# A change to a kernel

A Trainium2 kernel in raw Bass. Each change is traced through the code before it is run; then its result is given, and at the end why.

## The inputs

From the reference program:

~~~python
D_MODEL = 1024
BATCH = 1
SEQ = 1024
DEPTH = 1
RET_HEADS = 4
RET_DK = 128
RET_DV = 128
RET_CHUNK = 128
RET_W = RET_HEADS * RET_DK
RET_VW = RET_HEADS * RET_DV
ATT_Q_HEADS = 8
ATT_KV_HEADS = 2
ATT_HD = 64
ATT_QW = ATT_Q_HEADS * ATT_HD
ATT_KVW = ATT_KV_HEADS * ATT_HD
WINDOW = 128
ATT_BLOCK = 128
ROPE_THETA = 10000.0
D_FF = 2752
EPS = 1e-6
IN_SIZES = (RET_W, RET_W, RET_VW, RET_VW, ATT_QW, ATT_KVW, ATT_KVW, D_MODEL, D_MODEL)
IN_COLS = sum(IN_SIZES)
IN_SPLITS = tuple(int(v) for v in np.cumsum(IN_SIZES)[:-1])
kernel_name = "hybrid_retention_swa_macaron_block"
_drawn_inputs = setup_inputs
def setup_inputs(seed: int = 0) -> dict:
    key = jax.random.key(seed)
    ks = jax.random.split(key, 20)
    def w(k, shape, fan_in):
        return jax.random.normal(k, shape, jnp.float32) * (fan_in ** -0.5)
    def gain(k, n):
        return 1.0 + 0.02 * jax.random.normal(k, (DEPTH, n), jnp.float32)
    base_decay = np.log(-np.log(1.0 - 2.0 ** (-5.0 - np.arange(RET_HEADS)))).astype(np.float32)
    x = jax.random.normal(ks[0], (BATCH, SEQ, D_MODEL), jnp.float32)
    return {
        "x": x,
        "norm_ffn1": gain(ks[1], D_MODEL),
        "ffn1_w_in": w(ks[2], (DEPTH, D_MODEL, 2 * D_FF), D_MODEL),
        "ffn1_w_out": w(ks[3], (DEPTH, D_FF, D_MODEL), D_FF),
        "norm_mix": gain(ks[4], D_MODEL),
        "w_in": w(ks[5], (DEPTH, D_MODEL, IN_COLS), D_MODEL),
        "ret_decay_fwd": jnp.asarray(base_decay)[None] + 0.05 * jax.random.normal(ks[6], (DEPTH, RET_HEADS), jnp.float32),
        "ret_decay_bwd": jnp.asarray(base_decay)[None] + 0.05 * jax.random.normal(ks[7], (DEPTH, RET_HEADS), jnp.float32),
        "ret_gn_gain": gain(ks[8], RET_VW),
        "w_ret_out": w(ks[9], (DEPTH, RET_VW, D_MODEL), RET_VW),
        "att_sink": 0.5 * jax.random.normal(ks[10], (DEPTH, ATT_Q_HEADS), jnp.float32),
        "w_att_out": w(ks[11], (DEPTH, ATT_QW, D_MODEL), ATT_QW),
        "w_out": w(ks[12], (DEPTH, D_MODEL, D_MODEL), D_MODEL),
        "norm_ffn2": gain(ks[13], D_MODEL),
        "ffn2_w_in": w(ks[14], (DEPTH, D_MODEL, 2 * D_FF), D_MODEL),
        "ffn2_w_out": w(ks[15], (DEPTH, D_FF, D_MODEL), D_FF),
        "norm_final": 1.0 + 0.02 * jax.random.normal(ks[16], (D_MODEL,), jnp.float32),
    }
def setup_inputs(seed=0):
    import zlib
    import numpy as np
    out = dict(_drawn_inputs(seed))
    spreads = {}
    factors = {'norm_ffn1': 5.513,
     'norm_mix': 4.344,
     'ret_gn_gain': 24.035,
     'att_sink': 8.0,
     'norm_ffn2': 20.06,
     'norm_final': 8.167}
    for name, (base, spread) in spreads.items():
        noise = np.random.default_rng([zlib.crc32(name.encode()), seed]).standard_normal(out[name].shape)
        drawn = base * np.exp(spread * noise) if base else spread * noise
        out[name] = __import__('jax').numpy.asarray(drawn.astype(out[name].dtype))
    for name, factor in factors.items():
        out[name] = (out[name] * factor).astype(out[name].dtype)
    return out
~~~

## The kernel

This version passes the check below. Parts that the changes do not touch are left out, as marked.

~~~python
from contextlib import ExitStack
import numpy as np
import concourse.bass as bass
from concourse import mybir
F32 = mybir.dt.float32
F32R = mybir.dt.float32r
BF16 = mybir.dt.bfloat16
ALU = mybir.AluOpType
ACT = mybir.ActivationFunctionType
AX = mybir.AxisListType
P = 128
TOK = 1024
HALF = 512
# ... lines 14 to 17 left out
FB = FF // P
# ... lines 19 to 29 left out
NPROD = 7
T1, T2, T3, T4 = range(4)
NP = FB
NQ = (FB + 1) // 2
MO = (0, 1, 2, 3)
MO_LAST = (0, 3, 1, 2)
CHUNKS = (((0, 1), (0, 1)), ((2, 3), (2, 3)), ((4, 5), (0, 1)), ((6, 7), (2, 3)), ((8, 9, 10), (0, 1, 2)))
LASTC = len(CHUNKS) - 1
DORDER = (MO, MO, MO, MO, MO_LAST)
NS = 4 * len(CHUNKS)
NSPLIT = NPROD * (len(CHUNKS) + 1)
XO = (0, 4, 1, 5, 2, 6, 3, 7)
XL = (0, 4, 3, 7, 1, 5, 2, 6)
XK = (7, 3, 0, 1, 4, 5, 2, 6)
ADDS = KT - 3
ACC_AT = (0, 0, ADDS, ADDS + KT)
# ... lines 46 to 52 stand in the diff
U_ATT = U_RET + RH * RET_UNITS
U_GATE = U_ATT + QA + 2
U_MERGE = U_GATE + KT
U_OUT = U_MERGE + KT
U_TAIL2 = U_OUT + KT
KB = 1024
AT_X = 16512
# ... lines 60 to 63 left out
AT_W = AT_BLO + 32 * KB
# ... lines 65 to 74 left out
def block_program(nc, xT, wstream, win, wout, wodd, mats, grids, cols, params, rope, band, outT, x_spill, gate_spill,
                  b_spill):
    with ExitStack() as ctx:
# ... lines 78 to 124 left out
        WB = NPROD * 3 * P * 4
        hi2 = [at(f"hi2{b}", [P, NPROD, 3, P], F32R, offset=AT_W + 2 * b * WB) for b in range(2)]
        lo2 = [at(f"lo2{b}", [P, NPROD, 3, P], F32R, offset=AT_W + (2 * b + 1) * WB) for b in range(2)]
        third_at = [at(f"third{b}", [P, NPROD, 3, P], F32, offset=AT_W + (2 + b) * WB) for b in range(2)]
        st_w = at("st_w", [P, NPROD, 2, P], F32, offset=AT_W + 32 * KB)
# ... lines 130 to 216 left out
        traw, thi, tlo = sem("traw"), sem("thi"), sem("tlo")
# ... lines 218 to 223 left out
        craw = sem("craw")
        b_stored = [sem(f"b_stored{r}") for r in range(NPROD)]
# ... lines 226 to 264 left out
        def f32(a):
            return a.bitcast(F32)
# ... lines 267 to 280 left out
        COMBO_AT = (b11, b21, t2_at, t1_at, t3_at, b22, t4_at)
        def was_stored(Q, r, after):
            return of_tiles(Q, 16, 16 * SEED + 16 * after)
        def combined(Q, n):
            return of_tiles(Q, 4, SEED + n)
        def moving(t, a, r, ks):
            k4 = slice(ks.start + K4, ks.stop + K4)
            return (a[:, ks, L], a[:, k4, L], t[:, T2, ks, :], t[:, T1, ks, :], t[:, T3, ks, :], a[:, k4, R],
                    t[:, T4, ks, :])[r]
        def slots(c, late=False):
# ... lines 291 to 297 stand in the diff
            return LAST_PRODUCTS if s == NS - 1 else range(NPROD)
        def reads_of(s):
            return (1, 3, 4, 5, 2, 6, 7) if s == 0 else (1, 4, 3, 6, 5, 2, 7) if s == NS - 1 else (1, 3, 2, 4, 5, 6, 7)
        def product_count(f, s, r):
            return NPROD * (NS * f + s) + products_of(s).index(r) + 1
        def read_count(f, s, n):
            return NPROD * (NS * f + s) + reads_of(s).index(n) + 1
# ... lines 305 to 315 stand in the diff
        def raw_weights(s):
            if s == 0:
                return ((0, 2, st_w[:, 0:4, :, :], st_w[:, 4:NPROD, :, :]),)
            if s == 1:
                return ((0, 2, st_x1[:, :, :, :], st_x2[:, 0:3, :, :]),)
            if s == 2:
                return ((0, 2, raw_t4[:, :, :, :], raw_t3[:, 0:3, :, :]),)
            if s == 3:
                return ((0, 2, st_x2[:, :, :, :], raw_t1[:, 0:3, :, :]),)
            if s < NS - 2:
                h = 2 * (s % 2)
                parts = ((0, 2, b12_hi[:, :, 1, h:h + 2, :], b12_lo[:, 0:3, 1, h:h + 2, :]),)
                if s >= NS - 4:
                    third = third_at[s % 2][:, :, 2:3, :]
                    parts += ((2, 3, third[:, 0:4, :, :], third[:, 4:NPROD, :, :]),)
                return parts
            if s == NS - 2:
                return ((0, 3, t3_hi[:, :, 3, 0:3, :], t3_lo[:, 0:3, 3, 0:3, :]),)
            return ((0, 3, b12_hi[:, :, 1, 0:3, :], b12_lo[:, 0:3, 1, 0:3, :]),)
        def weights_in(f, s):
            return 32 * ((NS // 2 + 1) * f + s // 2 + (2 if s >= NS - 4 else 1))
        def sums_before(f, s):
            return 4 * ((NS + 2) * f + s + min(max(s - (NS - 4), 0), 2))
        @block.sync
        def _(sp):
            def load_w(n, parity, first=False):
                if not first:
                    sp.wait_ge(wlo_done, n - 1)
                sp.dma_start(stage[:, parity, :, :],
                             wstream[bass.ds(n, 1), :, :].rearrange("o p (k j) -> (o p) k j", k=KT)
                             ).then_inc(w_loaded[parity], 16)
            def load_x(m):
# ... lines 348 to 354 left out
            def store(q, r):
                sp.dma_start(b_spill[bass.ds(of_tiles(q, 1, 0), 1), r, :, :].rearrange("q p n -> (q p) n"), COMBO_AT[r]
                             ).then_inc(b_stored[r], 16)
            def store_first(f, q):
# ... lines 359 to 363 left out
                sp.wait_ge(craw, combined((q[0], q[1] + NQ * f), 1))
# ... lines 365 to 370 left out
            def store_combos(f, q):
                for n, r in ((2, 4), (3, 2), (4, 6)):
                    sp.wait_ge(craw, combined((q[0], q[1] + NQ * f), n))
                    store(q, r)
            def store_rest(f, q):
                store_products(f, q)
                store_combos(f, q)
            def pair_in(f, J, q, odd, second=True, first=True):
                if second:
                    sp.wait_ge(lo1, of_pair(J, 4, 4))
                    load_wb(of_pair(J, 1, 1))
                if odd:
                    store_rest(f, q)
                else:
                    store_first(f, q)
                if first:
                    sp.wait_ge(lo1, of_pair(J, 4, 6))
                    load_wa(of_pair(J, 1, 2))
            def reload_x(f, m):
                sp.dma_start(x[:, m, :], (xT if f == 0 else x_spill)[m, :, :]).then_inc(x_loaded[m], 16)
            def load_raw(f, c, r, late=False):
                qs = CHUNKS[c][0][2:] if late else CHUNKS[c][0][:2]
                sp.wait_ge(b_stored[r], 16 * SEED + 16 * (NQ * f + qs[-1] + 1))
                sp.dma_start(f32(moving(t_lo, a_lo, r, slots(c, late))),
                             b_spill[qs[0]:qs[-1] + 1, r, :, :].rearrange("q p n -> p q n")).then_inc(raw_loaded[r], 16)
            def ffn(f):
# ... lines 397 to 409 left out
                with sp.Fori(0, NP // 2 - 2) as i:
                    pair_in(f, (i, J0 + 2), (i, 1), False)
                    pair_in(f, (i, J0 + 3), (i, 1), True)
                sp.wait_ge(tlo, 4 * (f + 1))
                for m in (0, 4, 5):
                    reload_x(f, m)
                pair_in(f, (None, J0 + NP - 3), (None, NQ - 2), False)
                pair_in(f, (None, J0 + NP - 2), (None, NQ - 2), True, first=False)
                last = J0 + NP
                for r in range(NPROD):
                    sp.wait_ge(prod1, NPROD * (last - 1) + r + 1)
                    load_raw(f, 0, r)
                    if r == 2:
                        store_first(f, (None, NQ - 1))
                    if r == 3:
                        sp.wait_ge(c11_done, last)
# ... lines 426 to 428 left out
                    load_raw(f, 1, r)
                store_products(f, (None, NQ - 1))
                for m in (2, 6):
                    reload_x(f, m)
                sp.wait_ge(lo2_done, 2 * S0 + 3)
                reload_x(f, 3)
# ... lines 435 to 441 stand in the diff
                    sp.wait_ge(prod2, NPROD * (S0 + 4 * (c - 1)))
                    for r in range(NPROD):
                        sp.wait_ge(khi, nth_split(f, c - 1, r))
                        load_raw(f, c, r)
                for r in range(NPROD):
                    sp.wait_ge(khi, nth_split(f, LASTC, r))
                    sp.wait_ge(prod2, NPROD * (S0 + 4 * LASTC - 1) + r + 1)
                    load_raw(f, LASTC, r, late=True)
# ... lines 450 to 465 left out
            with sp.Fori(2, (U_OUT + 1) // 2) as i:
# ... lines 467 to 487 left out
        def _(pe):
# ... lines 489 to 497 left out
            def pass3(out_banks, k_range, parity, mhi, mlo, rows=None, ready=None, between=None):
                last = None
                w3 = (w_hi[:, parity, :, :], w_lo[:, parity, :, :])
                for k in k_range:
# ... lines 502 to 504 left out
                    last = k_step(out_banks, k, w3, mhi, mlo, r, k == k_range[0], k == k_range[-1])
                    if between is not None:
                        between(k)
                return last
# ... lines 509 to 535 left out
            def spread(nth, bank, chunks=range(CH)):
                pe.wait_ge(rinv_done, nth)
# ... lines 538 to 555 left out
            def weights2(b, r):
                return (lambda n: hi2[b][:, r, n, :]), (lambda n: lo2[b][:, r, n, :])
            def product1(J, set_at, r, ready=None, ks=range(K4)):
# ... lines 559 to 561 left out
                elif r == 2:
                    pe.wait_ge(lo1, of_pair(J, 4, 2))
                    pe.wait_ge(p1_copied, of_pair(J, 1, 1))
                elif r == 4:
                    pe.wait_ge(lo1, of_pair(J, 4, 3))
                    pe.wait_ge(u2_copied, of_pair(J, 1, 1))
                elif r == 5:
                    pe.wait_ge(p5_copied, of_pair(J, 1, 1))
                elif r == 6:
                    pe.wait_ge(lo1, of_pair(J, 4, 4))
                    pe.wait_ge(c22_done, of_pair(J, 1, 1))
                if ready is not None:
                    pe.wait_ge(tlo, ready)
                product(set_at + BANK_OF[r], r, ks, weights1(r), OPENS[r]).then_inc(prod1, 1)
            def pair_in(J, set_at):
                for r in range(NPROD):
                    product1(J, set_at, r)
            def pair_out(f, s):
                b, S, c = s % 2, NS * f + s, s // 4
                set_at = 3 * (1 - b)
                for r in products_of(s):
# ... lines 583 to 588 left out
                    elif r == (5 if s == NS - 1 else 4):
# ... lines 590 to 592 left out
                    elif r >= 4:
                        pe.wait_ge(xacc, read_count(f, s, r - 1))
                    def ready(n):
                        if s % 4 == 0 and n != 1:
                            pe.wait_ge(klo, nth_split(f, c, r, late=n == 2))
# ... lines 598 to 630 left out
            def ffn(f):
# ... lines 632 to 658 left out
                pair_in((None, NP * f + 1), 3)
                with pe.Fori(0, NP // 2 - 1) as i:
                    pair_in((i, NP * f + 2), 0)
                    pair_in((i, NP * f + 3), 3)
                pair_in((None, NP * f + NP - 1), 0)
# ... lines 664 to 679 left out
            unit(U_RET, U_RET % 2, 2 * (U_RET % 2), a_hi, a_lo, lambda k: pe.wait_ge(alo_done, KT + XK.index(k) + 1), k_range=XK)
# ... lines 681 to 727 left out
            with pe.Fori(1, RH) as h:
# ... lines 729 to 761 left out
            def attention_block(i, n, parity, before):
# ... lines 763 to 767 left out
                if before is None:
                    pe.wait_ge(evac, U_GATE)
                def slip(k):
                    if before is not None and 1 <= k <= 3:
                        turn_p(before, 1, k - 1)
                    if before is None and k == 0:
                        turn(kc2, 6, va_turned)
                pass3((0, None), range(KT), parity, a_hi, a_lo, between=slip).then_inc(half_done, 1)
                if before is not None:
                    values(before)
# ... lines 778 to 801 left out
            with pe.Fori(0, KT // 2) as i:
# ... lines 803 to 811 left out
            with pe.Fori(0, KT // 2) as i:
# ... lines 813 to 821 left out
        def _(act):
# ... lines 823 to 829 left out
            def high(p, m):
                act.activation(a_hi[:, m, :], x[:, m, :], ACT.Copy, scale=gain[p][:, m:m + 1]).then_inc(ahi_done, 1)
            def root(total, to=slice(0, CH)):
                act.activation(std[:, to], total, ACT.Sqrt, bias=eps_col, scale=1.0 / D).then_inc(std_done, 1)
            def spread_out(nth, bank):
                act.wait_ge(spread_done, nth)
# ... lines 836 to 886 left out
            def load_w2(f, s):
                kt = kt_of(s)
                src = (wout[4 * (LASTC * f) + s, :, :] if kt == 2 else wodd[4 * f + s % 4, :, :])
                src = src.rearrange("p (s k n) -> p s k n", s=4, k=kt)
                for k0, k1, g0, g1 in raw_weights(s):
                    act.dma_start(g0[:, 0:2, :, :], src[:, 0:2, k0:k1, :]).then_inc(w2_loaded[s % 2], 16)
                    act.dma_start(g1[:, 0:3:2, :, :], src[:, 2:4, k0:k1, :]).then_inc(w2_loaded[s % 2], 16)
            def high2(f, s):
                b, S = s % 2, NS * f + s
                parts = raw_weights(s)
                act.wait_ge(w2_loaded[b], weights_in(f, s))
                if s == 0:
                    act.wait_ge(prod1, NPROD * (NP * f + NP - 1) + 4)
                elif s == 1:
                    act.wait_ge(prod1, NPROD * NP * (f + 1))
                else:
                    act.wait_ge(prod2, NPROD * (S - 1))
                for g, (lo, hi) in enumerate(((0, 4), (4, NPROD))):
                    for n, (k0, k1, *src) in enumerate(parts):
                        act.wait_ge(comb2, sums_before(f, s) + 4 * n + 3 + g)
                        h = act.activation(hi2[b][:, lo:hi, k0:k1, :], src[g], ACT.Copy)
                    h.then_inc(hi2_done, 1)
            def combo_high(f, c, r, late=False):
                ks = slots(c, late)
                act.wait_ge(raw_loaded[r], 16 * ((LASTC + 2) * f + c + (2 if late else 1)))
                if c == 1 and r in (3, 4, 6):
                    act.wait_ge(lo2_done, 2 * (NS * f + (4 if r == 3 else 3)))
                act.activation(moving(t_hi, a_hi, r, ks), f32(moving(t_lo, a_lo, r, ks)), ACT.Copy).then_inc(khi, 1)
            def pair_in(J, set_at):
                late_weights(J)
                silu_first(J)
                copy_p1(J, set_at)
                copy_u2(J, set_at)
                next_weights(J, 0)
                copy_p5(J, set_at)
                next_weights(J, 1)
                silu_second(J)
            def last_pair_in(f, J, set_at):
                late_weights(J)
                silu_first(J)
# ... lines 927 to 945 stand in the diff
                act.dma_start(x_spill[m, :, :], x[:, m, :]).then_inc(x_spilled, 16)
            def square2(f, t):
                m = XL[t]
                act.wait_ge(xacc, NPROD * (NS * f + NS - 4 + t // 2) + (6 if t % 2 == 0 else 7))
                if f == 0:
                    spill(m)
                if t >= 4:
                    act.wait_ge(acc_done, ACC_AT[2 * f + 1] + 1)
                act.activation(sq2[t % 4], two(x[:, m, :]), ACT.Square).then_inc(sq_done, 1)
            def half_square(f, n):
                u, h = HALF_SQ[n]
                m = XL[KT - 2 + u]
# ... lines 958 to 963 stand in the diff
                def stored_all():
                    for r in range(NPROD):
                        act.wait_ge(b_stored[r], 16 * SEED + 16 * NQ * (f + 1))
                act.wait_ge(lo2_done, 2 * (S0 + 2))
                load_w2(f, 3)
                for s in range(2, NS - 1):
# ... lines 970 to 984 stand in the diff
                    elif s < NS - 2:
                        if s == 4:
                            high2(f, s)
                        act.wait_ge(lo2_done, 2 * (S0 + s + 1))
                        load_w2(f, s + 2)
                act.wait_ge(lo2_done, 2 * (S0 + NS - 1))
                for t in range(4):
                    square2(f, t)
                high2(f, NS - 1)
                if f == 0:
                    high(1, XK[0])
                    act.wait_ge(lo2_done, 2 * NS)
                    high(1, XK[1])
                for t in range(4, 6):
                    square2(f, t)
                if f == 0:
                    act.wait_ge(prod2, end - NPROD + 1)
                    for j in range(2, 4):
                        high(1, XK[j])
# ... lines 1004 to 1009 left out
                else:
                    act.wait_ge(prod2, end - 1)
                    for j in range(4, 6):
                        high(1, XK[j])
                for n in range(2, 4):
                    half_square(f, n)
                    if f == 0:
                        spill(XL[4 + n])
                        high(1, XK[4 + n])
# ... lines 1019 to 1023 left out
            def ffn(f):
# ... lines 1025 to 1055 left out
                act.wait_ge(tlo, 4 * f + 3)
# ... lines 1057 to 1069 left out
                silu_first(J1)
                copy_p1(J1, 3)
                next_weights(J1, 0)
                copy_u2(J1, 3)
                act.wait_ge(tail_step, 3 * f + 1)
                act.wait_ge(evac, U_TAIL2 * f + 1)
                act.activation(raw[0][0:64, :, :], tail_in[0:64, :, :], ACT.Silu).then_inc(tail_step, 1)
# ... lines 1077 to 1082 stand in the diff
                last_pair_in(f, (None, NP * f + NP - 1), 0)
                ffn_out(f)
            act.dma_start(par[:, :], params).then_inc(par_loaded, 16)
            act.dma_start(col[:, :], cols).then_inc(const_loaded, 16)
            act.dma_start(mat[:, :, :], mats).then_inc(const_loaded, 16)
            act.wait_ge(w_loaded[1], 16)
            act.activation(tw_hi[:, :, :], stage[:, 1, :, :], ACT.Copy).then_inc(whi_done, 1)
            act.wait_ge(par_loaded, 16)
            for t, m in enumerate(XO):
                act.wait_ge(x_loaded[m], 16)
                high(0, m)
# ... lines 1094 to 1112 left out
            def retention_head(h, last=False):
# ... lines 1114 to 1131 left out
                if last:
# ... lines 1133 to 1148 left out
            with act.Fori(0, RH - 1) as h:
                retention_head(h)
            retention_head(RH - 1, last=True)
# ... lines 1152 to 1175 left out
            def attention_block(i, n, b, before):
                split(n + 1, (U_GATE + b + 1) % 2)
                if before is not None:
                    evac_pT(before, 1)
# ... lines 1180 to 1183 left out
                if before is not None:
                    store_gate(before, n - 1, 1 - b)
                    output(before)
# ... lines 1187 to 1190 left out
            with act.Fori(1, CH // 2) as it:
# ... lines 1192 to 1207 left out
            def merge_step(i, b, last=False):
                act.wait_ge(gate_back[b], 32 * i + 32)
                act.activation(gate_in[:, b, :, :], gate_in[:, b, :, :], ACT.Sigmoid).then_inc(sig_done, 1)
                if not last:
# ... lines 1212 to 1219 left out
            with act.Fori(0, KT // 2 - 1) as i:
                for b in range(2):
                    merge_step(i, b)
                    load_gates(2 * i + (2 + b), b)
            for b in range(2):
                merge_step(KT // 2 - 1, b, last=b == 1)
            for j, m in enumerate(XO):
                n = U_OUT + j
# ... lines 1228 to 1236 stand in the diff
            def recip(nth, to=slice(0, CH)):
                dve.wait_ge(std_done, nth)
                dve.reciprocal(rinv[:, to], std[:, to]).then_inc(rinv_done, 1)
            def total(bank, n, to=slice(0, CH)):
                src = ps[:, bank, 0:n * CH].rearrange("p (m t) -> p t m", t=CH)
                dve.tensor_reduce(rinv[:, to], src[:, to, :], AX.X, ALU.add).then_inc(total_done, 1)
            def a_low_half(p, m, t, h):
                part = (L, R)[h]
                dve.wait_ge(ahi_done, t + 1)
                low = dve.scalar_tensor_tensor(out=a_lo[:, m, part], in0=x[:, m, part], scalar=gain[p][:, m:m + 1],
                                               in1=f32(a_hi[:, m, part]), op0=ALU.mult, op1=ALU.subtract)
                if h == 1:
                    low.then_inc(alo_done, 1)
            def a_low(p, m, t):
                dve.wait_ge(ahi_done, t + 1)
                dve.scalar_tensor_tensor(out=a_lo[:, m, :], in0=x[:, m, :], scalar=gain[p][:, m:m + 1],
                                         in1=f32(a_hi[:, m, :]), op0=ALU.mult, op1=ALU.subtract).then_inc(alo_done, 1)
# ... lines 1254 to 1267 left out
            def t_raw(f, k, which, after):
# ... lines 1269 to 1276 left out
                out, first, by, second, op = {
                    T1 + 1: (x[:, k, L], x[:, k, L], ng, x[:, k, R], ALU.add),
                    T2 + 1: (x[:, k4, R], x[:, k4, R], g4, x[:, k, L], ALU.subtract),
                    T3 + 1: (x[:, k, R], x[:, k4, R], g4, x[:, k, R], ALU.subtract),
                    T4 + 1: (x[:, k4, L], x[:, k4, L], g4, x[:, k4, R], ALU.subtract)}[which]
                dve.scalar_tensor_tensor(out=out, in0=first, scalar=by, in1=second, op0=ALU.mult, op1=op).then_inc(traw, 1)
            def t_low(f, t, nth):
                src = {T1: x[:, 0:K4, L], T2: x[:, K4:KT, R], T3: x[:, 0:K4, R], T4: x[:, K4:KT, L]}[t]
                dve.wait_ge(thi, 4 * f + nth)
                dve.tensor_tensor(t_lo[:, t, :, :], src, f32(t_hi[:, t, :, :]), ALU.subtract).then_inc(tlo, 1)
            def low1(J, g):
                lo, hi = GROUP1[g]
                dve.wait_ge(hi1, of_pair(J, 4, g + 1))
                dve.tensor_tensor(slots1(lo_a, lo_b, lo, hi), staged(lo, hi), f32(slots1(hi_a, hi_b, lo, hi)),
                                  ALU.subtract).then_inc(lo1, 1)
            def weight_sums(J):
                a11, a12 = st_a[:, 0, :], st_a[:, 1, :]
                s2, s1, a21, s4, a22 = (st_b[:, j, :] for j in range(5))
                dve.wait_ge(wa_loaded, of_pair(J, 16, 16))
                dve.wait_ge(wb_loaded, of_pair(J, 16, 16))
                dve.tensor_tensor(s1, a21, a22, ALU.add).then_inc(comb1, 1)
                dve.wait_ge(comb1, of_pair(J, 4, 1))
                dve.tensor_tensor(a21, a11, a21, ALU.subtract).then_inc(comb1, 1)
                dve.tensor_tensor(s2, s1, a11, ALU.subtract).then_inc(comb1, 1)
                dve.wait_ge(comb1, of_pair(J, 4, 3))
                dve.tensor_tensor(s4, a12, s2, ALU.subtract).then_inc(comb1, 1)
# ... lines 1303 to 1320 left out
            def product_left(J, to, Q):
                dve.wait_ge(sr1_done, of_pair(J, 1, 1))
                dve.wait_ge(c11_done, of_pair(J, 1, 1))
                dve.wait_ge(b_stored[0 if to == 0 else 1], was_stored(Q, 0, 0))
                dve.wait_ge(craw, combined(Q, 0))
                dve.tensor_tensor(b11 if to == 0 else b21, ub[:, L], gb[:, L], ALU.mult).then_inc(b1_done, 1)
            def product_right(J, to, Q):
                dve.wait_ge(sr2_done, of_pair(J, 1, 1))
                dve.wait_ge(c12_done, of_pair(J, 1, 1))
                if to == 1:
                    dve.wait_ge(b_stored[5], was_stored(Q, 5, 0))
                dve.wait_ge(craw, combined(Q, 0))
                dve.tensor_tensor(b12 if to == 0 else b22, ub[:, R], gb[:, R], ALU.mult).then_inc(b2_done, 1)
            def combo_low(f, c, r, late=False):
                ks = slots(c, late)
                dve.wait_ge(khi, nth_split(f, c, r, late))
                lo = moving(t_lo, a_lo, r, ks)
                dve.tensor_tensor(lo, f32(lo), f32(moving(t_hi, a_hi, r, ks)), ALU.subtract).then_inc(klo, 1)
            def pair_in(J, before, set_at, odd, Q):
                nxt = (J[0], J[1] + 1)
                c21(before, 3 - set_at)
                low1(J, 2)
                low1(J, 3)
                product_left(before, 1 if odd else 0, Q)
                c11(J, set_at)
                weight_sums(nxt)
                low1(nxt, 0)
                c22(J, set_at)
                low1(nxt, 1)
                c12(J, set_at)
                product_right(J, 0 if odd else 1, (Q[0], Q[1] + 1) if odd else Q)
            def last_pair_in(f, J, before, set_at, Q):
                c21(before, 3 - set_at)
                low1(J, 2)
                low1(J, 3)
                product_left(before, 0, Q)
                c11(J, set_at)
                for r in range(2):
# ... lines 1359 to 1365 stand in the diff
                combo_low(f, 0, 3)
                c21(J, set_at)
            def add_read(f, s, n, bank, m, part):
                dve.wait_ge(prod2, product_count(f, s, n - 1))
                if n in (2, 5, 6):
                    dve.wait_ge(xacc, read_count(f, s, {2: 1, 5: 4, 6: 3}[n]))
# ... lines 1372 to 1385 left out
            def add_squares(f, k):
                n = ACC_AT[2 * f + 1] + k
                dve.wait_ge(sq_done, SQ_AT[2 * f + 1] + k + 2)
                if k == 0:
                    dve.tensor_tensor(two(rstd[:, :]), sq2[0], sq2[1], ALU.add).then_inc(acc_done, 1)
                else:
                    dve.wait_ge(acc_done, n)
                    dve.tensor_tensor(two(rstd[:, :]), two(rstd[:, :]), sq2[(k + 1) % 4], ALU.add).then_inc(acc_done, 1)
            def second_combo(Q):
                dve.wait_ge(craw, combined(Q, 1))
                dve.wait_ge(b_stored[4], was_stored(Q, 4, 0))
                dve.tensor_tensor(t3_at, b22, b12, ALU.subtract).then_inc(craw, 1)
                dve.wait_ge(b_stored[2], was_stored(Q, 2, 0))
                dve.tensor_tensor(t2_at, b22, t1_at, ALU.subtract).then_inc(craw, 1)
            def third_combo(Q):
                dve.wait_ge(craw, combined(Q, 3))
                dve.wait_ge(b_stored[6], was_stored(Q, 6, 0))
                dve.tensor_tensor(t4_at, b21, t2_at, ALU.subtract).then_inc(craw, 1)
            def ffn_out(f):
                J, Q = (None, NP * f + NP - 1), (None, NQ * f + NQ - 1)
# ... lines 1406 to 1416 stand in the diff
                                product_left(J, 1, Q)
                        if s == 1 and n == 1:
                            dve.wait_ge(b2_done, NP * (f + 1))
                            second_combo(Q)
                        if s == 1 and n == 2:
                            dve.wait_ge(b1_done, NP * (f + 1))
                            third_combo(Q)
                        if n in split_at(s):
                            combo_low(f, s // 4 + 1, split_at(s)[n])
                        for r in late_split_at(s).get(n, ()):
# ... lines 1427 to 1434 stand in the diff
                            a_low_half(1, XK[(n - 4) // 2], KT + (n - 4) // 2, n % 2)
                        if f == 0 and s == NS - 1 and n in (3, 6, 5, 2):
                            j, h = {3: (2, 0), 6: (2, 1), 5: (3, 0), 2: (3, 1)}[n]
                            a_low_half(1, XK[j], KT + j, h)
                        if f == 1 and s == NS - 1 and n == 2:
                            dve.wait_ge(sums_done, 4)
# ... lines 1441 to 1446 left out
            def ffn(f):
                J0, Q0 = (None, NP * f), (None, NQ * f)
# ... lines 1449 to 1474 left out
                weight_sums(nxt)
# ... lines 1476 to 1490 left out
                second = (None, NP * f + 2)
                weight_sums(second)
                dve.wait_ge(tail_step, 3 * f + 3)
                dve.tensor_tensor(raw[0][0:64, :, :], raw[0][0:64, :, :], tail_up[0:64, :, :], ALU.mult).then_inc(tail_b, 1)
                low1(second, 0)
                c22(nxt, 3)
                low1(second, 1)
                c12(nxt, 3)
                dve.wait_ge(tail_b, f + 1)
                dve.wait_ge(b_stored[3], was_stored(Q0, 3, 0))
                dve.tensor_tensor(t1_at, b12, b11, ALU.subtract).then_inc(craw, 1)
# ... lines 1502 to 1505 left out
                product_right(nxt, 0, (None, NQ * f + 1))
                with dve.Fori(0, NP // 2 - 1) as i:
                    pair_in((i, NP * f + 2), (i, NP * f + 1), 0, False, (i, NQ * f + 1))
                    pair_in((i, NP * f + 3), (i, NP * f + 2), 3, True, (i, NQ * f + 1))
                last = NP * f + NP - 1
                last_pair_in(f, (None, last), (None, last - 1), 0, (None, NQ * f + NQ - 1))
# ... lines 1512 to 1516 left out
            for t, m in enumerate(XO):
                a_low(0, m, t)
                if t % 2 == 1:
# ... lines 1520 to 1522 left out
                    if t == 3:
                        weight_sums((None, 0))
# ... lines 1525 to 1562 left out
            def retention_head(h, last=False):
# ... lines 1564 to 1601 left out
                dve.tensor_tensor(y_lo[:, :], slot(6), f32(y_hi[:, :]), ALU.subtract).then_inc(ylo_done, 1)
# ... lines 1603 to 1606 left out
                dve.tensor_tensor(sq_lo[:, :], k_b[:, :], f32(sq_hi[:, :]), ALU.subtract).then_inc(sqlo_done, 1)
                n, bank = at_unit(6)
                if last:
# ... lines 1610 to 1624 left out
            with dve.Fori(0, RH - 1) as h:
                retention_head(h)
            retention_head(RH - 1, last=True)
# ... lines 1628 to 1649 left out
            def maxima(i, kv):
# ... lines 1651 to 1662 left out
                dve.tensor_tensor(snk[:, :], own, m8[:, :], ALU.subtract).then_inc(m_done, 1)
# ... lines 1664 to 1688 left out
            with dve.Fori(1, CH // 2) as it:
# ... lines 1690 to 1692 left out
            for t in range(2 * RH):
                src = y_ret[:, t, :] if t < RH else y_att[:, t - RH, :]
                dve.wait_ge(ahi_done, 2 * KT + t + 1)
                dve.tensor_tensor(a_lo[:, t, :], src, f32(a_hi[:, t, :]), ALU.subtract).then_inc(alo_done, 1)
            dve.memset(rstd[:, :], 0.0).then_inc(acc_zero, 1)
            with dve.Fori(0, KT // 2) as i:
                for b in range(2):
# ... lines 1700 to 1711 left out
                    dve.tensor_tensor(tile(b_lo, 2 * i + b), merged[:, :], f32(tile(b_hi, 2 * i + b)),
                                      ALU.subtract).then_inc(blo_done, 1)
            for j, m in enumerate(XO):
                n = U_OUT + j
                dve.wait_ge(x_back, 16 * (j + 1 + SEED))
                dve.wait_ge(unit_done, n + 1)
                dve.tensor_tensor(x[:, m, :], slot(4 + 2 * (n % 2)), x[:, m, :], ALU.add).then_inc(evac, 1)
                a_low(2, m, 3 * KT + j)
# ... lines 1720 to 1732 stand in the diff
                                         op0=ALU.mult, op1=ALU.mult).then_inc(out_done, 1)
            dve.wait_ge(spread_done, 4)
            for m in range(KT):
                scale_half(m, R, 5)
                if m == 3:
                    dve.wait_ge(sums_done, 5)
                    total(6, 3, slice(0, 4))
                elif m == 5:
# ... lines 1741 to 1745 left out
        def _(pool):
            def split(n, parity):
                pool.wait_ge(whi_done, n + 1)
                pool.tensor_tensor(w_lo[:, parity, :, :], stage[:, parity, :, :], f32(w_hi[:, parity, :, :]),
                                   ALU.subtract).then_inc(wlo_done, 1)
# ... lines 1751 to 1755 left out
            def scale_first(J):
                pool.wait_ge(silu1_done, of_pair(J, 1, 1))
                pool.tensor_tensor(gb[:, L], gb[:, L], rstd[:, L], ALU.mult).then_inc(sr1_done, 1)
            def scale_second(J):
                pool.wait_ge(c22_done, of_pair(J, 1, 1))
                pool.tensor_tensor(gb[:, R], gb[:, R], rstd[:, R], ALU.mult).then_inc(g2_scaled, 1)
                pool.wait_ge(silu2_done, of_pair(J, 1, 1))
                pool.tensor_tensor(gb[:, R], gb[:, R], rstd[:, R], ALU.mult).then_inc(sr2_done, 1)
            def first_combo(Q):
                pool.wait_ge(b_stored[3], was_stored(Q, 3, 0))
                pool.tensor_tensor(t1_at, b12, b11, ALU.subtract).then_inc(craw, 1)
            def rest_combos(J, Q):
                pool.wait_ge(b2_done, of_pair(J, 1, 0))
                pool.wait_ge(craw, combined(Q, 1))
                pool.wait_ge(b_stored[4], was_stored(Q, 4, 0))
                pool.tensor_tensor(t3_at, b22, b12, ALU.subtract).then_inc(craw, 1)
                pool.wait_ge(b_stored[2], was_stored(Q, 2, 0))
                pool.tensor_tensor(t2_at, b22, t1_at, ALU.subtract).then_inc(craw, 1)
                pool.wait_ge(b1_done, of_pair(J, 1, 0))
                pool.wait_ge(craw, combined(Q, 3))
                pool.wait_ge(b_stored[6], was_stored(Q, 6, 0))
                pool.tensor_tensor(t4_at, b21, t2_at, ALU.subtract).then_inc(craw, 1)
            def combos(J, odd, Q):
                if odd:
                    rest_combos(J, Q)
                else:
                    pool.wait_ge(b1_done, of_pair(J, 1, 0))
                    pool.wait_ge(b2_done, of_pair(J, 1, 0))
                    first_combo(Q)
            def pair_in(J, before, odd, Q):
                scale_first(before)
                combos(J, odd, Q)
                scale_second(J)
            def weight_sums2(f, s):
                pool.wait_ge(w2_loaded[s % 2], weights_in(f, s))
                for n, (k0, k1, g0, g1) in enumerate(raw_weights(s)):
                    at = sums_before(f, s) + 4 * n
                    a11, a12, s2, s1 = (g0[:, j, :, :] for j in range(4))
                    a21, s4, a22 = (g1[:, j, :, :] for j in range(3))
                    pool.tensor_tensor(s1, a21, a22, ALU.add).then_inc(comb2, 1)
                    pool.wait_ge(comb2, at + 1)
                    pool.tensor_tensor(a21, a11, a21, ALU.subtract).then_inc(comb2, 1)
                    pool.tensor_tensor(s2, s1, a11, ALU.subtract).then_inc(comb2, 1)
                    pool.wait_ge(comb2, at + 3)
                    pool.tensor_tensor(s4, a12, s2, ALU.subtract).then_inc(comb2, 1)
            def low2(f, s, g):
                b, S = s % 2, NS * f + s
                lo, hi = ((0, 4), (4, NPROD))[g]
                pool.wait_ge(hi2_done, 2 * S + g + 1)
                if s == 0:
                    pool.wait_ge(prod1, NPROD * (NP * f + NP - 1) + 5)
                    pool.wait_ge(lo2_done, 2 * S + 1)
                elif s == 1 and g == 0:
                    pool.wait_ge(lo2_done, 2 * S)
                for k0, k1, *src in raw_weights(s):
                    if k0 > 0:
                        pool.wait_ge(comb2, sums_before(f, s) + 8)
                    low = pool.tensor_tensor(lo2[b][:, lo:hi, k0:k1, :], src[g], f32(hi2[b][:, lo:hi, k0:k1, :]), ALU.subtract)
                low.then_inc(lo2_done, 1)
            def ffn(f):
                J0, Q0 = (None, NP * f), (None, NQ * f)
                pool.wait_ge(unit_done, U_TAIL2 * f + 1)
                pool.memset(raw[0], 0.0).then_inc(tail_step, 1)
                pool.wait_ge(rstd_done, 2 * f + 1)
# ... lines 1820 to 1837 stand in the diff
                    low2(f, s, 0)
                    low2(f, s, 1)
                if f == 0:
                    pool.wait_ge(whi_done, U_RET + 1)
                    pool.tensor_tensor(w_lo[:, 1, :, :], stage[:, 0, :, :], f32(w_hi[:, 1, :, :]), ALU.subtract
                                       ).then_inc(wlo_done, 1)
            pool.wait_ge(whi_done, 1)
            pool.tensor_tensor(tw_lo[:, :, :], stage[:, 1, :, :], f32(tw_hi[:, :, :]), ALU.subtract).then_inc(wlo_done, 1)
            for s in (exp_done, half_evac, yatt_done, pT_done, p_turned, pv_done, s_done, p_done, blo_done, craw):
                pool.sem_inc(s, SEED)
            for s in (*gate_spilled, x_back, *b_stored):
# ... lines 1849 to 1851 left out
            with pool.Fori(0, RH) as h:
# ... lines 1853 to 1866 left out
            with pool.Fori(0, CH // 2) as it:
# ... lines 1868 to 1879 left out
            with pool.Fori(0, KT // 2) as i:
# ... lines 1881 to 1908 left out
def kernel(**inputs):
# ... lines 1910 to 1963 left out
    b_spill = nc.dram_tensor("b_spill", [NQ, NPROD, P, HALF], F32).ap()
    block_program(nc, *aps, out, x_spill, gate_spill, b_spill)
    r = run_bass_kernel_spmd(nc, [arrays], core_ids=[0])
    return np.ascontiguousarray(r.results[0]["outT"].reshape(D, TOK).T)[None]
~~~

## The check

Each version is built for the chip and then run in the instruction-level simulator with its race detector on. The run must end, and the outputs must be finite and agree with the reference within bounds. A version can fail by a data race, a semaphore race, a deadlock, NaN or inf, wrong values, a read of memory that it has not written, or a refusal by the build. The simulator fills memory that was never written with NaN and refuses most reads of bytes that still belong to an earlier tile.

## Change 1, to the kernel above

~~~diff
--- before.py
+++ after.py
@@ -46,7 +46,9 @@
 SQ_AT = (0, KT, 2 * KT - 2, 3 * KT - 2)
 HALF_SQ = ((0, 1), (1, 1), (0, 0), (1, 0))
 LAST_PRODUCTS = (0, 3, 2, 5, 4, 1, 6)
-KLO1 = (0, 1, 2, 5, 4, 6, 3)
+SPLITS = ([(0, r, False) for r in range(NPROD)] + [(1, r, False) for r in (0, 1, 2, 5, 4, 6, 3)]
+          + [(c, r, False) for c in range(2, LASTC) for r in range(NPROD)] + [(LASTC, r, False) for r in range(6)]
+          + [(LASTC, 0, True), (LASTC, 1, True), (LASTC, 6, False)] + [(LASTC, r, True) for r in range(2, NPROD)])
 U_TAIL1 = 0
 U_RET = 1
 RET_UNITS = 6
@@ -291,7 +293,7 @@
             ks = CHUNKS[c][1]
             return slice(2, 3) if late else slice(ks[0], ks[0] + 2)
         def nth_split(f, c, r, late=False):
-            return NSPLIT * f + NPROD * (c + 1 if late else c) + (KLO1.index(r) if c == 1 else r) + 1
+            return NSPLIT * f + SPLITS.index((c, r, late)) + 1
         def kt_of(s):
             return len(CHUNKS[s // 4][0])
         def products_of(s):
@@ -305,11 +307,13 @@
         def split_at(s):
             if s >= NS - 4:
                 return {}
+            if s == NS - 5:
+                return {1: 5, 7: 6}
             if s < 4:
                 return ({}, {5: 0}, {1: 1, 5: 2, 6: 5}, {1: 4, 5: 6, 6: 3})[s]
             return ({5: 0}, {1: 1, 5: 2}, {1: 3, 5: 4}, {1: 5, 5: 6})[s % 4]
         def late_split_at(s):
-            return {NS - 5: {6: (0,), 7: (1,)}, NS - 4: {1: (2, 3), 3: (4,), 2: (5,), 4: (6,)}}.get(s, {})
+            return {NS - 5: {5: (0,), 6: (1,)}, NS - 4: {1: (2, 3), 3: (4,), 4: (5,), 5: (6,)}}.get(s, {})
         def highs_before(s):
             rs = [r for n, r in split_at(s - 1).items() if n != 1]
             return rs + [r for n, r in split_at(s).items() if n == 1]
@@ -435,7 +439,6 @@
                 for r in range(4, NPROD):
                     sp.wait_ge(khi, nth_split(f, 0, r))
                     load_raw(f, 1, r)
-                store_combos(f, (None, NQ - 1))
                 sp.wait_ge(lo2_done, 2 * (S0 + 3) + 1)
                 reload_x(f, 7)
                 for c in range(2, LASTC + 1):
@@ -927,19 +930,17 @@
                 copy_p1(J, set_at)
                 act.wait_ge(lo1, 4 * NP * (f + 1))
                 load_w2(f, 0)
-                load_w2(f, 1)
                 combo_high(f, 0, 0)
                 copy_u2(J, set_at)
                 combo_high(f, 0, 1)
                 copy_p5(J, set_at)
                 high2(f, 0)
-                combo_high(f, 0, 2)
-                combo_high(f, 0, 3)
+                for r in range(2, 5):
+                    combo_high(f, 0, r)
                 silu_second(J)
-                combo_high(f, 0, 4)
+                high2(f, 1)
                 combo_high(f, 0, 5)
                 silu_first((None, NP * (f + 1)))
-                high2(f, 1)
                 load_w2(f, 2)
                 combo_high(f, 0, 6)
             def spill(m):
@@ -958,6 +959,10 @@
                 act.wait_ge(xacc, NPROD * (NS * f + NS - 1) + 4 + n)
                 act.wait_ge(acc_done, ACC_AT[2 * f + 1] + 2 + u)
                 act.activation(sq2[2 + u][:, h, :], x[:, m, (L, R)[h]], ACT.Square).then_inc(sq_half, 1)
+            def store_combos(f, q):
+                for n, r in ((2, 4), (3, 2), (4, 6)):
+                    act.wait_ge(craw, combined((q[0], q[1] + NQ * f), n))
+                    act.dma_start(b_spill[q[1], r, :, :], COMBO_AT[r]).then_inc(b_stored[r], 16)
             def ffn_out(f):
                 S0 = NS * f
                 end = NPROD * NS * (f + 1)
@@ -970,15 +975,19 @@
                     c = (s - 1) // 4 + 1
                     if s != 4:
                         high2(f, s)
+                    if s == NS - 4:
+                        for r in range(2):
+                            combo_high(f, LASTC, r, late=True)
                     for r in highs_before(s):
                         combo_high(f, c, r)
                     if s == 2:
+                        store_combos(f, (None, NQ - 1))
+                    elif s == 3:
                         stored_all()
                         load_w2(f, 4)
-                    elif s == 3:
                         load_w2(f, 5)
                     elif s == NS - 4:
-                        for r in range(NPROD):
+                        for r in range(2, NPROD):
                             combo_high(f, LASTC, r, late=True)
                         act.wait_ge(prod2, NPROD * (S0 + s))
                         load_w2(f, s + 2)
@@ -1077,6 +1086,8 @@
                 copy_p5(J1, 3)
                 next_weights(J1, 1)
                 silu_second(J1)
+                act.wait_ge(tlo, 4 * (f + 1))
+                load_w2(f, 1)
                 with act.Fori(0, NP // 2 - 1) as i:
                     pair_in((i, NP * f + 2), 0)
                     pair_in((i, NP * f + 3), 3)
@@ -1228,9 +1239,9 @@
                 split(n + 1, (n + 1) % 2)
                 act.wait_ge(evac, n + 1)
                 act.dma_start(x_spill[m, :, :], x[:, m, :]).then_inc(x_spilled, 16)
+                high(2, m)
                 act.wait_ge(acc_done, ACC_AT[2] + j - 1)
                 act.activation((gs, sg)[j % 2][:, :], x[:, m, :], ACT.Square).then_inc(sq_done, 1)
-                high(2, m)
             ffn(1)
         @block.vector
         def _(dve):
@@ -1359,7 +1370,7 @@
                     combo_low(f, 0, r)
                 c22(J, set_at)
                 dve.wait_ge(hi2_done, 2 * NS * f + 1)
-                dve.tensor_tensor(lo2[0][:, 0:4, 0:2, :], st_w[:, 0:4, :, :], f32(hi2[0][:, 0:4, 0:2, :]), ALU.subtract
+                dve.tensor_tensor(lo2[0][:, 0:4, 0:2, :], raw_weights(0)[0][2], f32(hi2[0][:, 0:4, 0:2, :]), ALU.subtract
                                   ).then_inc(lo2_done, 1)
                 combo_low(f, 0, 2)
                 c12(J, set_at)
@@ -1406,11 +1417,8 @@
                 for s in range(NS):
                     def extra(n):
                         if s == 0:
-                            if n == 1:
-                                combo_low(f, 0, 4)
-                                combo_low(f, 0, 5)
-                            elif n == 4:
-                                combo_low(f, 0, 6)
+                            if n in (1, 3, 5):
+                                combo_low(f, 0, {1: 4, 3: 5, 5: 6}[n])
                             elif n == 2:
                                 product_right(J, 1, Q)
                             elif n == 7:
@@ -1427,8 +1435,8 @@
                             combo_low(f, LASTC, r, late=True)
                         if s == NS - 3 and n == 6:
                             add_squares(f, 0)
-                        elif s == NS - 2 and n in (1, 2):
-                            add_squares(f, n)
+                        elif s == NS - 2 and n in (1, 7):
+                            add_squares(f, 1 if n == 1 else 2)
                         elif s == NS - 1 and n in (1, 4):
                             add_squares(f, 3 if n == 1 else 4)
                         if f == 0 and s == NS - 2 and n >= 4:
@@ -1720,13 +1728,13 @@
                 if j % 2 == 1:
                     k = j // 2
                     if k == K4 - 1:
-                        weight_sums((None, NP))
                         low1((None, NP), 0)
                     dve.wait_ge(sq_done, SQ_AT[2] + j + 1)
                     dve.wait_ge(x_spilled, 16 * (KT + j + 1))
                     dve.wait_ge(alo_done, 3 * KT + j + 1)
                     for which, after in ((0, 0), (T1 + 1, 1), (T3 + 1, 2), (T2 + 1, 3), (T4 + 1, 4)):
                         t_raw(1, k, which, 5 * k + after if after else 0)
+            weight_sums((None, NP))
             ffn(1)
             def scale_half(m, part, bank):
                 dve.scalar_tensor_tensor(out=x[:, m, part], in0=x[:, m, part], scalar=gain[3][:, m:m + 1], in1=ps[:, bank, :],
@@ -1820,18 +1828,23 @@
                 scale_second(J0)
                 scale_first(J0)
                 scale_second((None, NP * f + 1))
-                with pool.Fori(0, NP // 2 - 1) as i:
+                with pool.Fori(0, NP // 2 - 2) as i:
                     pair_in((i, NP * f + 2), (i, NP * f + 1), False, (i, NQ * f + 1))
                     pair_in((i, NP * f + 3), (i, NP * f + 2), True, (i, NQ * f + 1))
-                last, Q = (None, NP * f + NP - 1), (None, NQ * f + NQ - 1)
-                scale_first((None, NP * f + NP - 2))
+                last, Q, before = (None, NP * f + NP - 1), (None, NQ * f + NQ - 1), (None, NQ * f + NQ - 2)
+                third, second = (None, NP * f + NP - 3), (None, NP * f + NP - 2)
+                pair_in(third, (None, NP * f + NP - 4), False, before)
+                scale_first(third)
+                combos(second, True, before)
+                weight_sums2(f, 1)
+                scale_second(second)
+                scale_first(second)
                 combos(last, False, Q)
                 weight_sums2(f, 0)
-                weight_sums2(f, 1)
+                low2(f, 0, 1)
                 scale_second(last)
-                low2(f, 0, 1)
+                low2(f, 1, 0)
                 scale_first(last)
-                low2(f, 1, 0)
                 low2(f, 1, 1)
                 for s in range(2, NS):
                     weight_sums2(f, s)
~~~

### Trace

1. Hunks in order.
- `KLO1` becomes `SPLITS`, a list of 42 entries, and `nth_split` indexes it (semaphores khi and klo).
- `split_at` and `late_split_at` change for s = NS-5 = 15 and s = 16.
- SP loses `store_combos` for the last Q. Act gains it at s == 2 (b_spill, b_stored[4], [2], [6]).
- Act `last_pair_in`: `load_w2(f, 1)` leaves, and `high2(f, 1)` and the combo highs move.
- Act loop: late highs 0 and 1 come before `highs_before(16)`. `stored_all` and `load_w2(f, 4)` move to s == 3.
- Act `ffn`: `load_w2(f, 1)` now comes before the pair loop, after tlo (st_x1, st_x2).
- Act output loop: `high(2, m)` goes before the Square.
- DVE: `st_w[:, 0:4]` is written as `raw_weights(0)[0][2]`; `extra` and `add_squares` positions move; `weight_sums((None, NP))` goes after the loop.
- Pool: one loop trip is peeled, `weight_sums2(f, 1)` moves ahead of `weight_sums2(f, 0)`, and low2 calls move.

2. Constants. FF = 2752 gives FB = 21, so NP = 21 and NQ = 11. CHUNKS has 5 entries, so LASTC = 4, NS = 20 and NSPLIT = 42. SPLITS holds 7 + 7 + 14 + 6 + 3 + 5 = 42. The stride per f agrees.

3. Does Act issue khi in SPLITS order? `highs_before(15)` takes r = 4 from `split_at(14)` and r = 5 from `split_at(15)[1]`. At s = 16 the code issues late 0 and late 1, then `highs_before(16)` = [6], then late 2 to 6. That is the list's tail exactly.

4. Does DVE issue klo in the same order? At s = 15 the reads go 1, 3, 2, 4, 5, 6, 7. The calls are r = 5 at n = 1, late 0 at n = 5, late 1 at n = 6, and r = 6 at n = 7. At s = 16 they are late 2 and 3 at n = 1, then 4 at n = 3, 5 at n = 4 and 6 at n = 5. The order matches.

5. Can s = 16 block itself? Read 6 needs product 5, which needs klo of late 5, issued at n = 4. Read 7 needs product 6, whose late 6 is issued at n = 5. Product r = 5 waits for read 4, already done. No cycle appears. Late load 0 on SP needs only `prod2` of 7 * 15 + 1, which PE reaches before DVE's read 5.

6. The moved stores: is b_stored still ordered? `second_combo` waits `b_stored[4]` and `b_stored[2]` at `was_stored(Q, r, 0)` before it raises craw, and `third_combo` does so for 6. Act waits craw at 2, 3 and 4, so all earlier stores on those semaphores have landed. Craw 4 comes from DVE at s = 1, n = 2, before its first wait on a chunk-1 high (n = 5). `stored_all` at s == 3 stands before `load_w2(f, 4)`. This move holds.

7. `high(2, m)` before the Square: t_raw rewrites x only after `sq_done`, `x_spilled` and `alo_done`. The last of these implies the high through `a_low`'s wait on `ahi_done`. All three of Act's readers of x are covered. For `weight_sums((None, NP))` after `low1((None, NP), 0)`, the first group appears to be slots a11 and a12, which the sums do not alter. The Act lines that make that group's hi1 are left out, so this is not settled further.

8. `load_w2(f, 1)` before the Act loop writes st_x1 and st_x2 once tlo reaches 4(f + 1), the same guard that SP gives its first reloads of x. The placement of these two tiles is left out, so aliasing cannot be settled. Its increments: `raw_weights(1)` has one part, hence two DMAs and 32 on w2_loaded[1]. `weights_in(0, 1)` = 32 * (0 + 0 + 1) = 32, so Pool's first wait is met.

9. Now Pool's new order. After `combos(second, True, before)` comes `weight_sums2(f, 1)`; only after `combos(last, False, Q)` comes `weight_sums2(f, 0)`. Do the comb2 thresholds follow the new order? The function sets
`at = sums_before(f, s) + 4 * n`, and `sums_before` returns `4 * ((NS + 2) * f + s + min(max(s - (NS - 4), 0), 2))`. No hunk touches it.

10. By hand for f = 0, s = 1, n = 0: `at` = 4 * (0 + 1 + 0) = 4. comb2 is 0 on entry, since no `weight_sums2` has run. `pool.tensor_tensor(s1, a21, a22, ALU.add).then_inc(comb2, 1)` takes it to 1. Next is `pool.wait_ge(comb2, at + 1)`, that is, comb2 >= 5. The four increments meant to fill 1 to 4 belong to `weight_sums2(f, 0)`, later in the same Pool program.

11. Could comb2 hold more from elsewhere? Every printed `then_inc(comb2, 1)` is in `weight_sums2` on Pool. The SEED loops name `exp_done ... craw` and `(*gate_spilled, x_back, *b_stored)`, without comb2. In the earlier order s = 0 had thresholds 1 and 3, consistent with a start from zero. DVE's own sums use comb1. Nothing printed can lift comb2 from 1 to 5.

12. What does the stall block? Pool stops before `scale_second(second)`, so sr2_done of pair NP - 2 never arrives, and DVE's `product_right` for that pair waits on `sr2_done`. Pool also never reaches `weight_sums2(f, 0)`, so Act's `high2(f, 0)` waits for comb2 >= 3 while the count stays 1. Pool waits for its own later instruction, whatever the schedule.

13. Remaining places. Act's `high2(f, 1)` after `high2(f, 0)` keeps hi2_done in s order, and Pool's low2 calls keep lo2_done in order: (0,1), (1,0), (1,1) after DVE's first. `raw_weights(0)[0][2]` is the same `st_w[:, 0:4, :, :]`. The peeled pairs NP - 3 and NP - 2 match trip i = 8 of the old loop (18 and 19).

14. Weighing: the comb2 threshold of 5 against a count of 1 is certain in the first ffn. The aliasing of st_x1 and st_x2 is only unknown. The forecast is a hang on Pool, with the other engines stopping behind it.

Verdict before the run: it deadlocks (chance of passing: 3 in 100).

### Result

The version deadlocked.

~~~text
DeadlockException: Deadlock detected!
simulate(): machine quiescent with 47 timeline(s) still parked — deadlock:
  core 0 I-10694: parked on SemWait { wait: SyncWait { sync_type: semaphore, id: 173, ant_name: Some("comb2"), wait_mode: sem_ge_imm, wait_value: Some(5), wait_reg: None }, receive_overhead_ns: 35 }
  core 0 I-1460: parked on SemWait { wait: SyncWait { sync_type: semaphore, id: 138, ant_name: Some("p1_copied"), wait_mode: sem_ge_imm, wait_value: Some(21), wait_reg: None }, receive_overhead_ns: 29 }
[cut]
~~~

## Trying a fix

Steps 9 to 11 found this: I-10694 is parked on comb2 at 5, step 10's threshold. The rest of the message is cut. `sums_before` must number s = 1 before s = 0; mending it there keeps Pool's new order and also corrects `high2`.

~~~diff
--- before.py
+++ after.py
@@ -340,5 +340,5 @@
             return 32 * ((NS // 2 + 1) * f + s // 2 + (2 if s >= NS - 4 else 1))
         def sums_before(f, s):
-            return 4 * ((NS + 2) * f + s + min(max(s - (NS - 4), 0), 2))
+            return 4 * ((NS + 2) * f + (1 - s if s < 2 else s) + min(max(s - (NS - 4), 0), 2))
         @block.sync
         def _(sp):
~~~

Pool now waits for 1 and 3 in s = 1, then 5 and 7 in s = 0. Act's `high2` waits for 7 and 8 at s = 0, and for 3 and 4 at s = 1, so each wait covers its own sums. From s = 2 on, and per f, the totals stay. The risk left is a race that the hang hid, chiefly over st_x1 and st_x2, whose placement is left out, or over the moved highs. A pass is likelier than not. Chance of passing: 82 in 100.

The patched version passed the check.

The run confirms that the remap cures the fault: the order of Pool's calls stays, the waits only follow it, and no order, overlap or part of the change is given up. The pass also meets the forecast's worry over st_x1, st_x2 and the moved highs, for the check's simulator at least, since the patched version was not run on a chip. No run tested those hunks alone. No other printed place needs the same mending.

## Why change 1 failed

A counting wait must cover the increments that it is for, and its threshold must be reachable without any increment that comes only after the wait. Only Pool raises `comb2` in the printed lines, so here the thresholds must follow Pool's issue order. The rule comes from the code and the message. Before the change, Pool called `weight_sums2` in the order of s, so the plain s in `sums_before` was also the issue order.

A chip would be harmed too (not run): the Trainium skill's page on debugging hangs lists an unsatisfiable semaphore wait as a usual cause of kernel hangs.

The trace in hindsight. The forecast before the first run was right, and by the real cause, which step 10 decided.

Step 5 is false in "needs only `prod2` of 7 * 15 + 1": SP also waits for `khi` at `nth_split(f, LASTC, 0)`, which is 29 for f = 0, and `load_raw` waits for `b_stored[0]`. The conclusion there does not depend on it.

Step 12's "Act's `high2(f, 0)` waits" is likely too far along: that call comes after `copy_p1` of the last pair, and PE was still parked on `p1_copied`, so Act probably stopped earlier.

The failing run already settles step 8's count, since Pool passed its `w2_loaded` wait. Steps 7 and 8 left doubts to unprinted lines; the patched version keeps those lines of the change, so the check met no fault there. Step 11 also could not see the body of the second SEED loop.

To carry over. When a change swaps two calls that raise one counting semaphore, recompute every threshold derived from their index, on the raising engine and on each reader, with the count at entry.
